# Two-layer trunk with pooling mixer, windowed attention and conv-gated feed-forward layers

A Trainium2 kernel in Tile, and a series of changes to it. Each change is traced through the code, then its result is given.

The kernel runs a pooling mixer, a feed-forward block, windowed attention with sinks and a second feed-forward block over three column chunks of 2, 3 and 3 blocks of 128. Most matmul operands are split into a rounded high half and a remainder, and `mm3` adds three products per weight block into one PSUM bank. Buffers come from one SBUF pool whose tags ("w", "raw", "lt", "h", "tmp", "acc0" to "acc2" and others) have a fixed number of slots, and from a PSUM pool with six "mm" and two "ln" banks. Attention is a software pipeline over 64 units: `att_s` at step n, `att_t` three steps later, `att_v` five steps later, with key/value projections and layer norms advanced as generators and output projections run as jobs beside it. Tile derives the semaphores from the tiles' access history, so every read waits for the writes that the code places before it.

## The inputs

The reference program's inputs, by name, type and shape:

~~~text
x_prompt: float32 [1, 1024, 1024]
x_sample: float32 [8, 1, 1024]
state_pool: float32 [1, 8, 15, 1024]
state_conv: float32 [2, 8, 2, 2816]
state_k_win: float32 [8, 128, 4, 64]
state_v_win: float32 [8, 128, 4, 64]
meta_tokens: float32 [16, 1024]
pool_w: float32 [1, 4, 256, 256]
pool_scale: float32 [1, 1024]
w_kv: float32 [1024, 512]
b_kv: float32 [512]
attn_w_q: float32 [1, 1024, 1024]
attn_b_q: float32 [1, 1024]
attn_sinks: float32 [1, 16]
attn_w_o: float32 [1, 1024, 1024]
attn_b_o: float32 [1, 1024]
ffn_w_in: float32 [2, 1024, 5632]
ffn_conv_w: float32 [2, 3, 2816]
ffn_conv_b: float32 [2, 2816]
ffn_w_out: float32 [2, 2816, 1024]
ln_mix_g: float32 [2, 1024]
ln_mix_b: float32 [2, 1024]
ln_ffn_g: float32 [2, 1024]
ln_ffn_b: float32 [2, 1024]
~~~

## The kernel

This version passes the check below.

~~~python
from contextlib import ExitStack, nullcontext
import concourse.bass as bass
import concourse.tile as tile
from concourse import mybir
from concourse._compat import with_exitstack
F32 = mybir.dt.float32
F32R = mybir.dt.float32r
AF = mybir.ActivationFunctionType
ALU = mybir.AluOpType
AX = mybir.AxisListType
P = 128
D = 1024
KT = D // P
SEQ = 1024
NMETA = 16
NS = 8
DFF = 2816
NF = DFF // P
ALPHA = 2.0 ** 0.5
EPS = 1e-5
NEG = -1e30
WINDOWS = (2, 4, 8, 16)
HALO = 16
CH = (2, 3, 3)
NCH = len(CH)
BLK0 = [sum(CH[:i]) for i in range(NCH)]
WP = [n * P for n in CH]
LEAD = [NMETA + NS] + [0] * (NCH - 1)
WX = [WP[i] + LEAD[i] for i in range(NCH)]
MOFF = NMETA - 2
NV = NS + 2
C_PSC = 0
C_LN = C_PSC + 8
C_CV = C_LN + 64
C_BQ = C_CV + 2 * 4 * NF
C_BK = C_BQ + 8
C_BO = C_BK + 2
NCOL = C_BO + 8
C_XS = 0
C_IC = C_XS + 8 * NS
C_SP = C_IC + 4 * NMETA
NCOL0 = C_SP + 4 * NS * 3
def r32(ap):
    return ap.bitcast(F32)
@with_exitstack
def trunk_kernel(ctx: ExitStack, tc: tile.TileContext, ins: dict, outs: dict):
    nc = tc.nc
    pool = ctx.enter_context(tc.tile_pool(name="sb", bufs=1))
    psum = ctx.enter_context(tc.tile_pool(name="ps", bufs=1, space=bass.MemoryType.PSUM))
    def bank(name, tag="mm"):
        return psum.tile([P, 512], F32, tag=tag, bufs=6 if tag == "mm" else 2, name=name)
    def tmp(shape, name, dt=F32):
        return pool.tile(shape, dt, tag="tmp", bufs=8, name=name)
    def ltmp(shape, name, dt=F32):
        return pool.tile(shape, dt, tag="lt", bufs=5, name=name)
    def tiny(shape, name):
        return pool.tile(shape, F32, tag="tiny", bufs=6, name=name)
    def hslot(shape, name, dt=F32R):
        return pool.tile(shape, dt, tag="h", bufs=12, name=name)
    cols = pool.tile([P, NCOL], F32, name="cols")
    ident = pool.tile([P, P], F32, name="ident")
    mask = pool.tile([P, 2, 256], F32, name="mask")
    nsink = pool.tile([P, 16], F32, name="nsink")
    sinkv = pool.tile([P, 2], F32, name="sinkv")
    ones = pool.tile([P, P], F32R, name="ones")
    epsc = pool.tile([P, 1], F32, name="epsc")
    cr = pool.tile([P, NF, NCH, 2], F32, name="carry")
    gs = pool.tile([P, NF, NS], F32, name="gs")
    pre = pool.tile([P, NF, NS], F32, name="pre")
    kb0 = pool.tile([P, 2, NMETA + NS], F32, name="kb0")
    q32 = pool.tile([P, 8, NV], F32, name="q32")
    def xh_tile(c, m, name, dt=F32R):
        return pool.tile([P, WX[c]], dt, tag=f"xh{c}_{m}", name=f"{name}{c}_{m}")
    xh = [[xh_tile(c, m, "xh") for m in range(KT)] for c in range(NCH)]
    xl = [pool.tile([P, KT, WX[c]], F32R, name=f"xl{c}") for c in range(NCH)]
    def col(i):
        return cols[:, i:i + 1]
    def load_w(src, name, tag="w", pieces=1, w=None):
        raw = pool.tile([P, 1024], F32, tag="raw", bufs=2, name=f"raw_{name}")
        nc.sync.dma_start(raw, src)
        if w is None:
            w = pool.tile([P, 2, 1024], F32R, tag=tag, bufs={"w": 4, "wo": 2}.get(tag, 1), name=f"w_{name}")
        n = 1024 // pieces
        for i in range(pieces):
            s = slice(i * n, (i + 1) * n)
            nc.scalar.copy(w[:, 0, s], raw[:, s])
            nc.gpsimd.tensor_tensor(w[:, 1, s], raw[:, s], r32(w[:, 0, s]), ALU.subtract)
        return w
    def mm3(out, wts, movs):
        n = len(wts)
        for k in range(n):
            (wh, wl), (mh, ml) = wts[k], movs[k]
            nc.tensor.matmul(out, lhsT=wh, rhs=mh, start=(k == 0), stop=False)
            nc.tensor.matmul(out, lhsT=wh, rhs=ml, start=False, stop=False)
            nc.tensor.matmul(out, lhsT=wl, rhs=mh, start=False, stop=(k == n - 1))
    def wparts(w, nk=KT):
        return [(w[:, 0, k * P:(k + 1) * P], w[:, 1, k * P:(k + 1) * P]) for k in range(nk)]
    def xparts(c, c0, c1):
        return [(xh[c][k][:, c0:c1], xl[c][:, k, c0:c1]) for k in range(KT)]
    def colsum(parts, W, name, on_pe, own=False, split=False, pairs=False, step=KT):
        ps = bank(f"ps_{name}", "ln")[:, :W]
        if on_pe:
            n = KT // 2 if pairs else KT
            for k in range(n):
                if pairs:
                    t = hslot([P, W], f"pr{k}_{name}", F32)
                    (nc.gpsimd if k < n // 2 else nc.vector).tensor_tensor(t, parts(2 * k), parts(2 * k + 1), ALU.add)
                else:
                    t = parts(k)
                nc.tensor.matmul(ps, lhsT=r32(ones), rhs=t, start=(k == 0), stop=(k == n - 1))
            return ps
        s = [None, None]
        for m in range(0, KT, 2):
            i = m // 2 % 2
            a, b = parts(m), parts(m + 1)
            eng = nc.vector if split and i else nc.gpsimd
            if s[i] is None:
                s[i] = a if own else ltmp([P, W], f"s{i}_{name}")
                eng.tensor_tensor(s[i], a, b, ALU.add)
            else:
                eng.tensor_tensor(s[i], s[i], a, ALU.add)
                eng.tensor_tensor(s[i], s[i], b, ALU.add)
            if (m + 2) % step == 0 and m + 2 < KT:
                yield
        s, s1 = s
        nc.gpsimd.tensor_tensor(s, s, s1, ALU.add)
        sh = ltmp([P, W], f"sh_{name}", F32R)
        sl = ltmp([P, W], f"sl_{name}", F32R)
        nc.scalar.copy(sh, s)
        nc.vector.tensor_tensor(sl, s, r32(sh), ALU.subtract)
        nc.tensor.matmul(ps, lhsT=ones, rhs=sh, start=True, stop=False)
        nc.tensor.matmul(ps, lhsT=ones, rhs=sl, start=False, stop=True)
        return ps
    def exp_tables():
        tc.keep_in_program_order(nc.scalar.preload_act_table_set("natural_log_exp_and_others"))
    marks = []
    def layer_norm(*args, **kw):
        for _ in ln_steps(*args, **kw):
            pass
    def ln_steps(z, W, lni, c, xo, name, out=None, on_pe=False, on_pool=(), lnexp=False, split=False, fin=False):
        again = isinstance(z, list)
        if not again:
            zt, z = z, [z[:, m, :] for m in range(KT)]
        mu = yield from colsum(lambda m: z[m], W, "mu" + name, on_pe, split=split, pairs=fin)
        yield
        def sq(m):
            zm = z[m]
            d = nc.vector.tensor_tensor(zm, zm, mu, ALU.subtract)
            if m == KT - 1:
                marks.append(d.ins)
            t = (hslot if fin else ltmp)([P, W], f"sq_{name}_{m}", F32)
            nc.scalar.activation(t, zm, AF.Square)
            return t
        var = yield from colsum(sq, W, "var" + name, on_pe, own=True, split=split, step=2 if again else KT)
        yield
        rstd = ltmp([P, W], f"rstd_{name}")
        if lnexp:
            nc.scalar.activation(rstd, var, AF.Ln, bias=epsc)
            nc.scalar.activation(rstd, rstd, AF.Exp, scale=-0.5)
        else:
            nc.scalar.activation(rstd, var, AF.Sqrt, bias=epsc)
            nc.vector.reciprocal(rstd, rstd)
        yield
        for m in range(KT):
            g, b = col(C_LN + 16 * lni + m), col(C_LN + 16 * lni + 8 + m)
            zm = z[m]
            y = ltmp([P, W], f"y_{name}_{m}") if again else zm
            if m in on_pool:
                nc.gpsimd.tensor_tensor(y, zm, rstd, ALU.mult)
                zm = y
                if again:
                    xh[c][m] = xh_tile(c, m, "xa")
                if fin:
                    nc.gpsimd.tensor_scalar(zm, zm, g, b, ALU.mult, ALU.add)
                else:
                    nc.scalar.activation(zm, zm, AF.Identity, bias=b, scale=g)
                if out is None:
                    h, l = xh[c][m][:, xo:xo + W], xl[c][:, m, xo:xo + W]
                    nc.scalar.copy(h, zm)
                    nc.gpsimd.tensor_tensor(l, zm, r32(h), ALU.subtract)
            else:
                nc.vector.scalar_tensor_tensor(y, zm, g, rstd, ALU.mult, ALU.mult)
                zm = y
                if again:
                    xh[c][m] = xh_tile(c, m, "xa")
                if out is not None:
                    nc.scalar.activation(zm, zm, AF.Identity, bias=b)
                else:
                    h, l = xh[c][m][:, xo:xo + W], xl[c][:, m, xo:xo + W]
                    nc.scalar.activation(h, zm, AF.Identity, bias=b)
                    nc.vector.scalar_tensor_tensor(l, zm, b, r32(h), ALU.add, ALU.subtract)
            if m % 2 == 1:
                if out is not None:
                    nc.sync.dma_start(out[:, m - 1:m + 1, :], zt[:, m - 1:m + 1, :])
                yield
    def acc_tile(c, W, name):
        return pool.tile([P, KT, W], F32, tag=f"acc{c}", name=name)
    def pool_raw(c, g):
        Wr = HALO + WP[c]
        r0 = NMETA + BLK0[c] * P
        raw = pool.tile([P, 2, Wr], F32, tag="wo" if g == 3 else "raw", bufs=2, name=f"praw{c}_{g}")
        nc.sync.dma_start(raw, ins["xq"][:, 2 * g:2 * g + 2, r0:r0 + Wr])
        return raw
    W0 = HALO + NMETA + WP[0]
    raw0 = pool.tile([P, KT, W0], F32, tag="acc1", name="raw0")
    pw = [hslot([P, 2, 2, P], f"pw{g}", F32) for g in range(4)]
    cols0 = ltmp([P, NCOL0], "cols0")
    spt = tmp([P, 4, NS, 15], "spt")
    for k0, k1 in ((0, 2), (6, 8)):
        nc.sync.dma_start(raw0[:, k0:k1], ins["xq"][:, k0:k1, :W0])
        if k0 == 0:
            nc.sync.dma_start(cols0, ins["cols0"])
            nc.sync.dma_start(pw[0], ins["pw"][:, :512])
            nc.sync.dma_start(pw[1], ins["pw"][:, 512:1024])
    nc.sync.dma_start(cols, ins["cols"])
    nc.sync.dma_start(raw0[:, 2:6], ins["xq"][:, 2:6, :W0])
    nc.sync.dma_start(spt, ins["sp"])
    nc.sync.dma_start(pw[2], ins["pw"][:, 1024:1536])
    nc.sync.dma_start(pw[3], ins["pw"][:, 1536:])
    xst = cols0[:, C_XS:C_XS + 8 * NS].rearrange("p (k s) -> p k s", s=NS)
    invc = cols0[:, C_IC:C_IC + 4 * NMETA].rearrange("p (g t) -> p g t", g=4)
    spl = cols0[:, C_SP:C_SP + 12 * NS].rearrange("p (k s r) -> p k s r", s=NS, r=3)
    nc.vector.memset(r32(ones), 1.0 / D)
    nc.vector.memset(epsc, EPS)
    def pool_chunk(c):
        W = WX[c]
        z = acc_tile(c, W, f"zp{c}")
        Ws = WP[c] + (NMETA if c == 0 else 0)
        p0 = HALO + Ws - WP[c]
        if c == 0:
            dsm = ltmp([P, KT, NS], "dsm")
        raws, curs, last = {}, {}, {}
        def sums(g):
            raws[g] = raw0[:, 2 * g:2 * g + 2, :] if c == 0 else pool_raw(c, g)
            for kk in range(2):
                k = 2 * g + kk
                mk = hslot if c and g == 3 else tmp
                bufs = [mk([P, HALO + Ws], f"pt{i}_{c}_{k}", F32) for i in range(1 if g == 0 else 2)]
                cur, sh, lo, i = raws[g][:, kk, :], 1, 0, 0
                while sh < WINDOWS[g]:
                    lo += sh
                    eng = nc.gpsimd if g == 3 or sh == 4 else nc.vector
                    eng.tensor_tensor(bufs[i][:, lo:], cur[:, lo:], cur[:, lo - sh:HALO + Ws - sh], ALU.add)
                    cur, sh, i = bufs[i], sh * 2, 1 - i
                curs[k] = cur
        def rest(g):
            w, raw = WINDOWS[g], raws[g]
            dt = hslot([P, 2, W], f"pd{c}_{g}", F32)
            ks = slice(2 * g, 2 * g + 2)
            for kk in range(2):
                x, cur = raw[:, kk, :], curs[2 * g + kk]
                if c == 0:
                    nc.vector.tensor_tensor(dt[:, kk, :NMETA], cur[:, HALO:HALO + NMETA], invc[:, g, :], ALU.mult)
                    nc.vector.tensor_tensor(dt[:, kk, :NMETA], dt[:, kk, :NMETA], x[:, HALO:HALO + NMETA], ALU.subtract)
                last[g] = nc.vector.scalar_tensor_tensor(dt[:, kk, LEAD[c]:], cur[:, p0:], 1.0 / w, x[:, p0:], ALU.mult, ALU.subtract).ins
            if c == 0:
                if w == 2:
                    nc.vector.tensor_tensor(dsm[:, ks], spl[:, ks, :, 2], xst[:, ks], ALU.add)
                else:
                    st = spl[:, ks] if g == 1 else spt[:, 2 * g - 4:2 * g - 2, :, 16 - w:]
                    nc.vector.tensor_reduce(dsm[:, ks], st, AX.X, ALU.add)
                    nc.vector.tensor_tensor(dsm[:, ks], dsm[:, ks], xst[:, ks], ALU.add)
                nc.vector.scalar_tensor_tensor(dt[:, :, NMETA:NMETA + NS], dsm[:, ks], 1.0 / w, xst[:, ks], ALU.mult, ALU.subtract)
            yield
            nc.scalar.mul(z[:, ks, LEAD[c]:], raw[:, :, p0:], ALPHA)
            if c == 0:
                nc.scalar.mul(z[:, ks, :NMETA], raw[:, :, HALO:HALO + NMETA], ALPHA)
                nc.scalar.mul(z[:, ks, NMETA:NMETA + NS], xst[:, ks], ALPHA)
            for e in range(2):
                m = 2 * g + e
                ps = bank(f"pp{c}_{m}")[:, :W]
                for kk in range(2):
                    nc.tensor.matmul(ps, lhsT=pw[g][:, kk, e, :], rhs=dt[:, kk, :], start=(kk == 0), stop=(kk == 1))
                nc.vector.scalar_tensor_tensor(z[:, m, :], ps, col(C_PSC + m), z[:, m, :], ALU.mult, ALU.add)
        sums(3)
        for g in range(4):
            with tc.issue_after(last[g - 1]) if c == 0 and g else nullcontext():
                if g < 3:
                    sums(g)
                r = rest(g)
                next(r)
            next(r, 0)
        return z
    def cvc(L, j, f):
        return C_CV + (L * 4 + j) * NF + f
    def ffn_pre(L):
        st = pool.tile([P, NF, 2, NS], F32, tag="tmp", bufs=8, name=f"st{L}")
        nc.sync.dma_start(st, ins["sc"][L])
        def bc(j):
            return cols[:, cvc(L, j, 0):cvc(L, j, 0) + NF].rearrange("p (f o) -> p f o", o=1).broadcast_to([P, NF, NS])
        nc.gpsimd.tensor_tensor(pre, st[:, :, 0, :], bc(0), ALU.mult)
        nc.gpsimd.tensor_tensor(pre, pre, bc(3), ALU.add)
        nc.gpsimd.tensor_tensor(st[:, :, 1, :], st[:, :, 1, :], bc(1), ALU.mult)
        nc.gpsimd.tensor_tensor(pre, pre, st[:, :, 1, :], ALU.add)
    def ffn(L, first_w):
        gx0 = [0 if L == 0 or c else MOFF for c in range(NCH)]
        ux0 = [0 if L == 0 or c else NMETA for c in range(NCH)]
        lead = [WX[c] - ux0[c] - WP[c] for c in range(NCH)]
        UW = [WX[c] - ux0[c] for c in range(NCH)]
        wg, wu = first_w
        hts, wos, acc = {}, {}, {}
        def ffn1(f, c, wg, wu):
            W, WG, n = UW[c], WX[c] - gx0[c], WP[c]
            pg = bank(f"pg{L}_{f}_{c}")[:, :WG]
            mm3(pg, wparts(wg), xparts(c, gx0[c], WX[c]))
            pu = bank(f"pu{L}_{f}_{c}")[:, :W]
            mm3(pu, wparts(wu), xparts(c, ux0[c], WX[c]))
            w0, w1, w2, b = (col(cvc(L, j, f)) for j in range(4))
            ct = tmp([P, W], f"c{L}_{f}_{c}")
            if c == 0 and L == 0:
                ns = NMETA + n
                g = tmp([P, 2 + ns], f"g{L}_{f}_{c}")
                nc.gpsimd.memset(g[:, 0:2], 0.0)
                nc.scalar.copy(g[:, 2:2 + NMETA], pg[:, :NMETA])
                nc.scalar.copy(gs[:, f, :], pg[:, NMETA:NMETA + NS])
                nc.scalar.copy(g[:, 2 + NMETA:], pg[:, NMETA + NS:])
                t1 = tmp([P, ns], f"t{L}_{f}_{c}")
                nc.gpsimd.tensor_scalar(t1, g[:, 0:ns], w0, b, ALU.mult, ALU.add)
                nc.vector.scalar_tensor_tensor(t1, g[:, 1:1 + ns], w1, t1, ALU.mult, ALU.add)
                nc.vector.scalar_tensor_tensor(ct[:, :NMETA], g[:, 2:2 + NMETA], w2, t1[:, :NMETA], ALU.mult, ALU.add)
                nc.vector.scalar_tensor_tensor(ct[:, NMETA + NS:], g[:, 2 + NMETA:], w2, t1[:, NMETA:], ALU.mult, ALU.add)
            else:
                ns = n
                g = tmp([P, 2 + n], f"g{L}_{f}_{c}")
                if c == 0:
                    nc.scalar.copy(g[:, 0:2], pg[:, 0:2])
                    nc.scalar.copy(gs[:, f, :], pg[:, 2:2 + NS])
                else:
                    nc.gpsimd.tensor_copy(g[:, 0:2], cr[:, f, c - 1, :])
                nc.scalar.copy(g[:, 2:], pg[:, WG - n:])
                cc = ct[:, lead[c]:]
                nc.gpsimd.tensor_scalar(cc, g[:, 0:n], w0, b, ALU.mult, ALU.add)
                nc.vector.scalar_tensor_tensor(cc, g[:, 1:1 + n], w1, cc, ALU.mult, ALU.add)
                nc.vector.scalar_tensor_tensor(cc, g[:, 2:], w2, cc, ALU.mult, ALU.add)
            nc.gpsimd.tensor_copy(cr[:, f, c, :], g[:, ns:ns + 2])
            if c == 0:
                nc.vector.scalar_tensor_tensor(ct[:, lead[0] - NS:lead[0]], gs[:, f, :], w2, pre[:, f, :], ALU.mult, ALU.add)
            nc.scalar.activation(ct, ct, AF.Silu)
            nc.vector.tensor_tensor(ct, ct, pu, ALU.mult)
            ht = hslot([P, 2, W], f"h{L}_{f}_{c}")
            nc.scalar.copy(ht[:, 0, :], ct)
            nc.vector.tensor_tensor(ht[:, 1, :], ct, r32(ht[:, 0, :]), ALU.subtract)
            hts[f, c] = ht
        def ffn2(gi, c):
            fs = (2 * gi, 2 * gi + 1)
            W = UW[c]
            if gi == 0:
                acc[c] = acc_tile(c, W, f"acc{L}_{c}")
            for m in range(KT):
                ps = bank(f"po{L}_{gi}_{c}_{m}")[:, :W]
                wts = [(wos[f][:, 0, m * P:(m + 1) * P], wos[f][:, 1, m * P:(m + 1) * P]) for f in fs]
                mm3(ps, wts, [(hts[f, c][:, 0, :], hts[f, c][:, 1, :]) for f in fs])
                a = acc[c][:, m, :]
                if gi == 0:
                    h, l = r32(xh[c][m][:, ux0[c]:]), r32(xl[c][:, m, ux0[c]:])
                    nc.vector.scalar_tensor_tensor(a, h, ALPHA, ps, ALU.mult, ALU.add)
                    nc.vector.scalar_tensor_tensor(a, l, ALPHA, a, ALU.mult, ALU.add)
                else:
                    nc.vector.tensor_tensor(a, a, ps, ALU.add)
        def ffn2_last(gi, c):
            f0, f1 = 2 * gi, 2 * gi + 1
            W, n, done = UW[c], 4, {}
            def part(m, f, start):
                if start:
                    done[m] = bank(f"po{L}_{gi}_{c}_{m}")[:, :W]
                ms = slice(m * P, (m + 1) * P)
                ht = hts[f, c]
                for i, (s, t) in enumerate(((0, 0), (0, 1), (1, 0))):
                    nc.tensor.matmul(done[m], lhsT=wos[f][:, s, ms], rhs=ht[:, t, :], start=(start and i == 0), stop=(not start and i == 2))
            for m in range(n):
                part(m, f0, True)
            for m in range(KT):
                if m >= n:
                    part(m, f0, True)
                part(m, f1, False)
                nc.vector.tensor_tensor(acc[c][:, m, :], acc[c][:, m, :], done[m], ALU.add)
        def ffn_ln(c):
            o0 = 0 if c == 0 else NS + BLK0[c] * P
            fin = L == 1 and c == NCH - 1
            return ln_steps(acc[c], UW[c], 2 * L + 1, c, ux0[c], f"f{L}{c}", out=outs["yT"][:, :, o0:o0 + UW[c]] if L == 1 else None,
                            on_pe=fin, on_pool=(6, 7), lnexp=c >= NCH - 2, split=True, fin=fin)
        def load_wo(f, tag="wo"):
            wos[f] = load_w(ins["wout"][L, f], f"wo{L}_{f}", tag)
        def load_in(f, tag="w"):
            return load_w(ins["win"][L, f], f"g{L}_{f}", tag), load_w(ins["win"][L, NF + f], f"u{L}_{f}", tag)
        win = {0: first_w, 1: load_in(1), 2: load_in(2, "wo")}
        for c in range(NCH):
            for f in range(3):
                ffn1(f, c, *win[f])
        win[3] = load_in(3)
        load_wo(0)
        load_wo(1)
        gi = 0
        for f in range(3, NF - 2):
            win[f + 1] = load_in(f + 1)
            for c in range(NCH):
                ffn1(f, c, *win[f])
            if f == 3 or f % 2 == 0:
                for c in range(NCH):
                    ffn2(gi, c)
                gi += 1
                load_wo(2 * gi)
                load_wo(2 * gi + 1)
        win[NF - 1] = load_in(NF - 1)
        lns = []
        for c in range(NCH):
            ffn1(NF - 2, c, *win[NF - 2])
            if c == 0:
                for cc in range(NCH):
                    ffn2(gi, cc)
                load_wo(NF - 2)
                load_wo(NF - 1)
            ffn1(NF - 1, c, *win[NF - 1])
            if c == NCH - 1:
                exp_tables()
                for _ in lns[0]:
                    if L == 1:
                        break
            ffn2_last(gi + 1, c)
            lns = lns + [ffn_ln(c)]
            if c == NCH - 2:
                for _ in range(2):
                    next(lns[-1])
            else:
                if L == 1 and c == NCH - 1:
                    next(lns[1])
                    next(lns[1])
                    with tc.issue_after(marks[-1]):
                        for _ in lns[0]:
                            pass
                for _ in lns[-1]:
                    pass
                lns = []
        nc.sync.dma_start(outs["ncp"][L], cr[:, :, NCH - 1, :])
        nc.sync.dma_start(outs["ncs"][L], gs)
    first = None
    exp_tables()
    for c in range(NCH):
        z = pool_chunk(c)
        layer_norm(z, WX[c], 0, c, 0, f"m0{c}", on_pe=(c < 2), on_pool=(6, 7), lnexp=True)
        if c == 1:
            first = (load_w(ins["win"][0, 0], "g0_0"), load_w(ins["win"][0, NF], "u0_0"))
            ffn_pre(0)
    for t, n in ((ident, "ident"), (mask, "mask"), (nsink, "sinkb")):
        nc.sync.dma_start(t, ins[n])
    nc.sync.dma_start(sinkv[:80], ins["sinkv"])
    nc.gpsimd.tensor_scalar(nsink, nsink, -1.0, None, ALU.mult)
    ffn(0, first)
    nc.sync.dma_start(outs["npp"], ins["xtail"])
    nc.sync.dma_start(outs["nps"][:, :14 * D], ins["spn"][:, D:])
    nc.sync.dma_start(outs["nps"][:, 14 * D:], ins["xsn"])
    nc.sync.dma_start(outs["nco"], ins["sco"])
    nc.sync.dma_start(outs["kold"], ins["kn"][:, 256:])
    nc.sync.dma_start(outs["vold"], ins["vn"][:, 256:])
    KS = [pool.tile([P, 2, 9 * P], F32R, tag="wo", bufs=2, name=f"KS{c}") for c in range(2)]
    V0 = pool.tile([P, 1 + CH[0], 2, 256], F32R, tag="acc0", name="V0")
    V1 = pool.tile([P, 8 - CH[0], 2, 256], F32R, tag="acc2", name="V1")
    def vblk(b):
        return V0[:, b] if b <= CH[0] else V1[:, b - 1 - CH[0]]
    bvb = hslot([P, 256], "bvb", F32)
    nc.sync.dma_start(bvb, ins["bv"])
    wk = [load_w(ins["wk"][i], f"wk{i}") for i in range(2)]
    wv = [load_w(ins["wv"][:, 1024 * i:1024 * (i + 1)], f"wv{i}") for i in range(2)]
    for i in range(2):
        nc.gpsimd.memset(r32(KS[i][:, :, :P]), 0.0)
    nc.gpsimd.memset(r32(V0[:, 0]), 0.0)
    def proj_k(c, i):
        ps = bank(f"pk{c}_{i}")[:, :WX[c]]
        mm3(ps, wparts(wk[i]), xparts(c, 0, WX[c]))
        b = col(C_BK + i)
        if c == 0:
            n0 = LEAD[0]
            nc.scalar.activation(kb0[:, i, :n0], ps[:, :n0], AF.Identity, bias=b)
        d0 = P + BLK0[c] * P
        segs = [(LEAD[c], WX[c], d0)] + ([(0, LEAD[0], 0)] if c == 0 else [])
        for a, e, o in segs:
            for hf in range(2):
                rs, os_ = slice(64 * hf, 64 * hf + 64), slice(64 - 64 * hf, 128 - 64 * hf)
                hi = KS[i][rs, hf, o:o + e - a]
                nc.scalar.activation(hi, ps[rs, a:e], AF.Identity, bias=b[rs])
                nc.vector.scalar_tensor_tensor(KS[i][os_, hf, o:o + e - a], ps[rs, a:e], b[rs], r32(hi), ALU.add, ALU.subtract)
        if c == NCH - 1:
            kt = tmp([P, P], f"kout{i}")
            nc.scalar.activation(kt, ps[:, WX[c] - P:], AF.Identity, bias=b)
            nc.sync.dma_start(outs["kp"][:, i, :], kt)
    vb0 = ltmp([P, 256], "vb0")
    def proj_v(c):
        blks = ([(0, 0, LEAD[0])] if c == 0 else []) + [(1 + BLK0[c] + j, LEAD[c] + j * P, P) for j in range(CH[c])]
        for bi, x0, M in blks:
            ps = bank(f"pv{bi}")
            n = 0
            for k in range(KT):
                w = wv[k // 4]
                ws = slice((k % 4) * 256, (k % 4 + 1) * 256)
                for xx, s in ((xh[c][k], 0), (xl[c][:, k], 0), (xh[c][k], 1)):
                    nc.tensor.matmul(ps[:M, :256], lhsT=xx[:, x0:x0 + M], rhs=w[:, s, ws], start=(n == 0), stop=(n == 3 * KT - 1))
                    n += 1
            v = vb0 if bi == 0 else tmp([P, 256], f"v{bi}")
            vt = vblk(bi)
            nc.vector.tensor_tensor(v[:M], ps[:M, :256], bvb[:M], ALU.add)
            nc.scalar.copy(vt[:M, 0, :], v[:M])
            nc.vector.tensor_tensor(vt[:M, 1, :], v[:M], r32(vt[:M, 0, :]), ALU.subtract)
            if bi == 8:
                nc.sync.dma_start(outs["vp"], v)
            yield
    O = {}
    class Q:
        def __init__(self, c, t, w):
            self.c, self.t, self.x0 = c, t, (MOFF if c == 0 else 0)
            self.W, self.n, self.done = WX[c] - self.x0, WP[c], 0
            self.ps = bank(f"pq{c}_{t}")[:, :self.W]
            self.q1 = hslot([P, 2, self.n], f"q1_{c}_{t}")
            self.q2 = hslot([P, 2, self.n], f"q2_{c}_{t}")
            self.w = w
        def slice(self, upto):
            mv = xparts(self.c, self.x0, WX[self.c])
            wt = wparts(self.w)
            for n in range(self.done, upto):
                k, i = divmod(n, 3)
                nc.tensor.matmul(self.ps, lhsT=wt[k][i // 2], rhs=mv[k][i % 2], start=(n == 0), stop=(n == 3 * KT - 1))
            self.done = upto
            if upto == 3 * KT:
                self.finish()
        def finish(self):
            ps, t = self.ps, self.t
            b = col(C_BQ + t)
            if self.c == 0:
                nc.scalar.activation(q32[:, t, :], ps[:, :NV], AF.Identity, bias=b)
            pq = ps[:, self.W - self.n:]
            for i in range(2):
                rs, os_ = slice(64 * i, 64 * i + 64), slice(64 - 64 * i, 128 - 64 * i)
                hi = self.q1[rs, i, :]
                nc.scalar.activation(hi, pq[rs], AF.Identity, bias=b[rs])
                nc.sync.dma_start(r32(self.q2[os_, i, :]), r32(hi))
            for i in range(2):
                rs, os_ = slice(64 * i, 64 * i + 64), slice(64 - 64 * i, 128 - 64 * i)
                hi, lo = self.q1[rs, i, :], self.q2[rs, i, :]
                nc.vector.scalar_tensor_tensor(lo, pq[rs], b[rs], r32(hi), ALU.add, ALU.subtract)
                nc.sync.dma_start(r32(self.q1[os_, i, :]), r32(lo))
    def att_s(u, q):
        c, t, j = u
        ps = bank(f"s{c}_{t}_{j}")
        e = tmp([P, 2, 257], f"e{c}_{t}_{j}")
        mx = tiny([P, 2, 2], f"mx{c}_{t}_{j}")
        kb = BLK0[c] + j
        for i in range(2):
            o = ps[:, 256 * i:256 * i + 256]
            kk = KS[t // 4][:, i, kb * P:kb * P + 256]
            nc.tensor.matmul(o, lhsT=q.q1[:, i, j * P:(j + 1) * P], rhs=kk, start=True, stop=False)
            nc.tensor.matmul(o, lhsT=q.q2[:, i, j * P:(j + 1) * P], rhs=kk, start=False, stop=True)
        ns = nsink[:, 2 * t:2 * t + 2]
        nc.gpsimd.tensor_copy(e[:, :, 256], ns)
        for i in range(2):
            nc.vector.tensor_tensor_reduce(e[:, i, :256], ps[:, 256 * i:256 * i + 256], mask[:, 0 if kb == 0 else 1, :], -0.125,
                                           ns[:, i:i + 1], ALU.add, ALU.min, mx[:, 0, i:i + 1])
            nc.scalar.activation(e[:, i, :], e[:, i, :], AF.Exp, bias=mx[:, 0, i:i + 1], scale=-1.0, accum_out=mx[:, 1, i:i + 1])
        nc.vector.reciprocal(mx[:, 1, :], mx[:, 1, :])
        for i in range(2):
            nc.vector.tensor_scalar(e[:, i, :256], e[:, i, :256], mx[:, 1, i:i + 1], None, ALU.mult)
        return e
    def att_t(u, e):
        c, t, j = u
        tp = bank(f"tp{c}_{t}_{j}")
        for k in range(2):
            for i in range(2):
                nc.tensor.transpose(out=tp[:, k * 256 + i * P:k * 256 + (i + 1) * P], in_=e[:, i, k * P:(k + 1) * P], identity=ident)
        ph, pl = (ring[:, k, :] for k in next(slots))
        nc.scalar.copy(ph, tp)
        nc.vector.tensor_tensor(pl, tp, r32(ph), ALU.subtract)
        return ph, pl
    def att_v(u, ph, pl):
        c, t, j = u
        kb = BLK0[c] + j
        vs = slice((t // 4) * P, (t // 4 + 1) * P)
        if j == 0:
            O[c, t] = hslot([P, 2, WP[c] + (NV if c == 0 else 0)], f"o{c}_{t}")
        o = O[c, t]
        av = bank(f"av{c}_{t}_{j}")[:, :256]
        n = 0
        for k in range(2):
            V = vblk(kb + k)
            for s, p_ in ((0, ph), (0, pl), (1, ph)):
                nc.tensor.matmul(av, lhsT=V[:, s, vs], rhs=p_[:, k * 256:(k + 1) * 256], start=(n == 0), stop=(n == 5))
                n += 1
        a = (NV if c == 0 else 0) + j * P
        parts = [(slice(64 * i, 64 * i + 64), av[64 * i:64 * i + 64, i * P:(i + 1) * P]) for i in range(2)]
        for rs, src in parts:
            nc.scalar.copy(o[rs, 0, a:a + P], src)
        for rs, src in parts:
            nc.vector.tensor_tensor(o[rs, 1, a:a + P], src, r32(o[rs, 0, a:a + P]), ALU.subtract)
    def load_state(i):
        kv = pool.tile([P, 2, NS, P], F32, tag="w", bufs=4, name=f"kv{i}")
        nc.sync.dma_start(kv[:, 0], ins["kst"][i])
        nc.sync.dma_start(kv[:, 1], ins["vst"][i])
        nc.gpsimd.tensor_copy(kv[:, 0, :, 0], kb0[:, i, NMETA:NMETA + NS])
        nc.sync.dma_start(kv[0:1, 1, :, :], vb0[NMETA:NMETA + NS, i * P:(i + 1) * P])
        return kv
    def att_virtual(i, kv):
        NR = NV * 8
        kst, vst = kv[:, 0], kv[:, 1]
        qb = tmp([P, NV, 8], f"qb{i}")
        nc.gpsimd.memset(qb, 0.0)
        for hf in range(2):
            rs = slice(64 * hf, 64 * hf + 64)
            nc.vector.tensor_copy(qb[rs, :, 4 * hf:4 * hf + 4], q32[rs, 4 * i:4 * i + 4, :].rearrange("p g v -> p v g"))
        yield
        ps = bank(f"vs{i}")
        vmask = tmp([P, P], f"vmask{i}")
        nc.sync.dma_start(vmask[:NR], ins["vmask"])
        nc.tensor.matmul(ps[:NMETA, :16], lhsT=kb0[:, i, :NMETA], rhs=qb[:, :2, :], start=True, stop=True)
        for v in range(2, NV):
            nc.tensor.matmul(ps[:, v * 8:v * 8 + 8], lhsT=kst[:, v - 2, :], rhs=qb[:, v, :], start=True, stop=True)
        st = tmp([P, NR], f"vst{i}")
        nc.gpsimd.memset(st[:, :16], 0.0)
        nc.vector.tensor_copy(st[:NMETA, :16], ps[:NMETA, :16])
        nc.vector.tensor_copy(st[:, 16:], ps[:, 16:NR])
        yield
        tp = bank(f"vt{i}")
        nc.tensor.transpose(out=tp[:NR, :P], in_=st, identity=ident)
        e = tmp([P, P], f"ve{i}")
        mx = tiny([P, 4], f"vm{i}")
        sk = sinkv[:NR, i:i + 1]
        nc.vector.tensor_tensor_reduce(e[:NR], tp[:NR, :P], vmask[:NR], 0.125, sk, ALU.add, ALU.max, mx[:NR, 0:1])
        nc.gpsimd.tensor_scalar(mx[:NR, 1:2], mx[:NR, 0:1], -1.0, None, ALU.mult)
        nc.scalar.activation(e[:NR], e[:NR], AF.Exp, bias=mx[:NR, 1:2], accum_out=mx[:NR, 2:3])
        nc.scalar.activation(mx[:NR, 3:4], sk, AF.Exp, bias=mx[:NR, 1:2])
        nc.gpsimd.tensor_tensor(mx[:NR, 2:3], mx[:NR, 2:3], mx[:NR, 3:4], ALU.add)
        nc.vector.reciprocal(mx[:NR, 2:3], mx[:NR, 2:3])
        nc.vector.tensor_scalar(e[:NR], e[:NR], mx[:NR, 2:3], None, ALU.mult)
        yield
        tp2 = bank(f"vt2{i}")
        nc.tensor.transpose(out=tp2[:, :NR], in_=e[:NR], identity=ident[:NR, :NR])
        pt = tmp([P, NR], f"vp{i}")
        nc.vector.tensor_copy(pt, tp2[:, :NR])
        yield
        av = bank(f"vav{i}")
        nc.tensor.matmul(av[:, :16], lhsT=vb0[:NMETA, i * P:(i + 1) * P], rhs=pt[:NMETA, :16], start=True, stop=True)
        for v in range(2, NV):
            nc.tensor.matmul(av[:, v * 8:v * 8 + 8], lhsT=vst[:, v - 2, :], rhs=pt[:, v * 8:v * 8 + 8], start=True, stop=True)
        avr = av[:, :NR].rearrange("p (v g) -> p v g", g=8)
        for g in range(4):
            for hf in range(2):
                rs = slice(64 * hf, 64 * hf + 64)
                o = O[0, 4 * i + g]
                nc.scalar.copy(o[rs, 0, :NV], avr[rs, :, 4 * hf + g])
                nc.vector.tensor_tensor(o[rs, 1, :NV], avr[rs, :, 4 * hf + g], r32(o[rs, 0, :NV]), ALU.subtract)
    def o_weights(c, half, mp):
        return load_w(ins["wo"][half, mp], f"wo_{c}_{half}_{mp}", pieces=2)
    def o_piece(c, half, m, w, z):
        x0 = MOFF if c == 0 else 0
        W = WX[c] - x0
        ps = bank(f"pz{c}_{half}_{m}", "ln")[:, :W]
        o = (m % 2) * 512
        wts = [(w[:, 0, o + k * P:o + (k + 1) * P], w[:, 1, o + k * P:o + (k + 1) * P]) for k in range(4)]
        mm3(ps, wts, [(O[c, 4 * half + t][:, 0, :], O[c, 4 * half + t][:, 1, :]) for t in range(4)])
        if half == 0:
            y = tmp([P, W], f"zx{c}_{m}")
            nc.scalar.activation(y, r32(xh[c][m][:, x0:]), AF.Identity, bias=col(C_BO + m), scale=ALPHA)
            nc.vector.scalar_tensor_tensor(y, r32(xl[c][:, m, x0:]), ALPHA, y, ALU.mult, ALU.add)
            z.append(xh_tile(c, m, "z", F32)[:, :W])
            nc.vector.tensor_tensor(z[m], y, ps, ALU.add)
        else:
            nc.vector.tensor_tensor(z[m], z[m], ps, ALU.add)
    def later_kv():
        vals = (None for c in range(1, NCH) for _ in proj_v(c))
        next(vals)
        yield
        for i in range(2):
            proj_k(2, i)
            yield
        for _ in vals:
            yield
    for i in range(2):
        proj_k(0, i)
    for _ in proj_v(0):
        pass
    for i in range(2):
        proj_k(1, i)
    heads = [(c, t) for c in range(NCH) for t in range(8)]
    ring = pool.tile([P, 6, 512], F32R, tag="acc1", name="ring")
    slots = iter([(k, k + 1) for _ in range(64) for k in (4, 0, 2)])
    early = ring[:, :4, :].rearrange("p (a b) c -> p a (b c)", a=2)
    wq = {0: load_w(ins["wq"][0], "wq0", pieces=2, w=early)}
    qs = {heads[0]: Q(0, 0, wq[0])}
    qs[heads[0]].slice(24)
    fill = later_kv()
    next(fill)
    nc.sync.dma_start(outs["knew"], kb0[:, :, NMETA:NMETA + NS])
    nc.sync.dma_start(outs["vnew"], vb0[NMETA:NMETA + NS, :])
    exp_tables()
    LAG_T, LAG_V = 3, 5
    units = [(c, t, j) for c, t in heads for j in range(CH[c])]
    es, pts, side, jobs = {}, {}, [], []
    for c in range(NCH):
        base = units.index((c, 0, 0))
        for half, at in ((0, base + 6 * CH[c] + 3), (1, base + 8 * CH[c] + LAG_V)):
            jobs += [(at + m, c, half, m) for m in range(KT)]
    wo, za, lns = {}, {}, []
    def want_wo(i):
        if i < len(jobs) and jobs[i][1:] not in wo:
            _, c, half, m = jobs[i]
            w = o_weights(c, half, m // 2)
            wo[c, half, m], wo[c, half, m + 1] = w, w
    def run_job(i):
        _, c, half, m = jobs[i]
        if (half, m) == (0, 0):
            za[c] = []
        o_piece(c, half, m, wo[c, half, m], za[c])
        if (half, m) == (1, KT - 1):
            lns.append(ln_steps(za[c], WX[c] - (MOFF if c == 0 else 0), 2, c, MOFF if c == 0 else 0, f"m1{c}", lnexp=True, on_pool=(1, 3, 5, 7)))
    ji = 0
    for n in range(len(units) + LAG_V + 1):
        if n < len(units):
            c, t, j = units[n]
            h = heads.index((c, t))
            if h + 1 < len(heads):
                nc_, nt_ = heads[h + 1]
                if j == 0:
                    wq[h + 1] = load_w(ins["wq"][nt_], f"wq{h + 1}", pieces=2, w=early if h == 0 else None)
                    qs[nc_, nt_] = Q(nc_, nt_, wq[h + 1])
                if c == 0 and j == 0 and t in (3, 5):
                    kv = load_state(t // 4)
                qs[nc_, nt_].slice(24 * (j + 1) // CH[c])
            if c == 0 and j == 0 and t in (3, 7):
                side.append((n, att_virtual(t // 4, kv)))
            es[n] = att_s(units[n], qs[c, t])
        if 0 <= n - LAG_T < len(units):
            pts[n - LAG_T] = att_t(units[n - LAG_T], es.pop(n - LAG_T))
        if 0 <= n - LAG_V < len(units):
            att_v(units[n - LAG_V], *pts.pop(n - LAG_V))
        next(fill, 0)
        if n % 3 == 0:
            for g in lns:
                next(g, 0)
        for n0, g in list(side):
            if (n - n0 < 3 or n - n0 >= LAG_V + 1) and next(g, 0) == 0:
                side.remove((n0, g))
        if ji < len(jobs) and n >= jobs[ji][0] - 3:
            want_wo(ji)
        if ji < len(jobs) and n >= jobs[ji][0]:
            want_wo(ji + 1)
            want_wo(ji + 2)
            run_job(ji)
            ji += 1
    first = None
    while ji < len(jobs):
        want_wo(ji)
        want_wo(ji + 2)
        if ji == len(jobs) - 4:
            first = (load_w(ins["win"][1, 0], "g1_0"), load_w(ins["win"][1, NF], "u1_0"))
        run_job(ji)
        ji += 1
    for g in lns:
        for _ in g:
            pass
    ffn_pre(1)
    ffn(1, first)
_OUTS = {
    "yT": (P, KT, NS + SEQ), "npp": (15, D), "nps": (NS, 15 * D), "ncp": (2, P, NF, 2), "ncs": (2, P, NF, NS),
    "nco": (2 * NS, DFF), "kold": (NS, 127 * 256), "vold": (NS, 127 * 256), "kp": (P, 2, P), "vp": (P, 256),
    "knew": (P, 2, NS), "vnew": (NS, 256),
}
def _lay_out(inputs):
    import numpy as np
    a = {k: np.asarray(v) for k, v in inputs.items()}
    f = np.float32
    o = {}
    def fm(x):
        return x.T.reshape(-1, P, x.shape[0]).transpose(1, 0, 2)
    xp, xs, meta = a["x_prompt"][0], a["x_sample"][:, 0], a["meta_tokens"]
    o["xq"] = fm(np.concatenate([np.zeros((HALO, D), f), meta, xp], 0))
    sp = a["state_pool"][0]
    spf = sp.reshape(NS, 15, KT, P).transpose(3, 2, 0, 1)
    o["sp"] = spf[:, 4:]
    o["spn"] = sp.reshape(NS, 15 * D)
    o["xsn"] = xs
    o["xtail"] = xp[-15:]
    o["sc"] = a["state_conv"].reshape(2, NS, 2, NF, P).transpose(0, 4, 3, 2, 1)
    o["sco"] = a["state_conv"][:, :, 1].reshape(2 * NS, DFF)
    o["kst"] = a["state_k_win"].transpose(2, 3, 0, 1).reshape(2, P, NS, P)
    o["vst"] = a["state_v_win"].reshape(NS, P, 2, P).transpose(2, 1, 0, 3)
    o["kn"] = a["state_k_win"].reshape(NS, P * 256)
    o["vn"] = a["state_v_win"].reshape(NS, P * 256)
    o["pw"] = a["pool_w"][0].reshape(4, 2, P, 256).transpose(2, 0, 1, 3).reshape(P, 2048)
    wkv = a["w_kv"]
    o["wk"] = wkv[:, :256].reshape(KT, P, 2, P).transpose(2, 1, 0, 3).reshape(2, P, 1024)
    o["wv"] = wkv[:, 256:].reshape(KT, P, 256).transpose(1, 0, 2).reshape(P, 2048)
    wq = a["attn_w_q"][0].reshape(KT, P, 2, 2, 4, 64)
    o["wq"] = wq.transpose(2, 4, 1, 0, 3, 5).reshape(8, P, 1024)
    wo = a["attn_w_o"][0].reshape(2, 2, 4, 64, KT, P)
    wo = wo.transpose(0, 4, 1, 3, 2, 5).reshape(2, 4, 2, P, 4, P)
    o["wo"] = wo.transpose(0, 1, 3, 2, 4, 5).reshape(2, 4, P, 1024)
    o["win"] = a["ffn_w_in"].reshape(2, KT, P, 2 * NF, P).transpose(0, 3, 2, 1, 4).reshape(2, 2 * NF, P, 1024)
    o["wout"] = a["ffn_w_out"].reshape(2, NF, P, 1024)
    bq = a["attn_b_q"][0].reshape(2, 2, 4, 64).transpose(1, 3, 0, 2).reshape(P, 8)
    def pc(v):
        return v.reshape(-1, P).T
    parts = [pc(a["pool_scale"][0])]
    for L in range(2):
        parts += [pc(a["ln_mix_g"][L]), pc(a["ln_mix_b"][L]), pc(a["ln_ffn_g"][L]), pc(a["ln_ffn_b"][L])]
    for L in range(2):
        parts += [pc(a["ffn_conv_w"][L, j]) for j in range(3)] + [pc(a["ffn_conv_b"][L])]
    parts += [bq, pc(a["b_kv"][:256]), pc(a["attn_b_o"][0])]
    o["cols"] = np.concatenate(parts, 1)
    o["bv"] = np.broadcast_to(a["b_kv"][256:], (P, 256))
    sk = a["attn_sinks"][0].reshape(2, 2, 4)
    o["sinkb"] = np.broadcast_to(sk.transpose(0, 2, 1).reshape(16), (P, 16))
    o["sinkv"] = np.broadcast_to(sk.reshape(2, 8).T[None], (NV, 8, 2)).reshape(NV * 8, 2)
    i, j = np.arange(P)[:, None], np.arange(P)[None, :]
    cur = j <= i
    first = (j < NMETA) & (j - NMETA > i - P)
    m = np.stack([np.concatenate([first, cur], 1), np.concatenate([j > i, cur], 1)], 1)
    o["mask"] = np.where(m, f(0), f(NEG))
    vm = np.ones((NV, 8, P), bool)
    vm[0] = np.arange(P) < NMETA - 1
    vm[1] = np.arange(P) < NMETA
    o["vmask"] = np.where(vm.reshape(NV * 8, P), f(0), f(NEG))
    t = np.arange(NMETA) + 1
    invc = np.broadcast_to(np.stack([f(1) / np.minimum(w, t).astype(f) for w in WINDOWS]).reshape(1, -1), (P, 4 * NMETA))
    o["cols0"] = np.concatenate([fm(xs).reshape(P, -1), invc, spf[:, :4, :, 12:].reshape(P, -1)], 1)
    o["ident"] = np.eye(P, dtype=f)
    return {k: np.ascontiguousarray(v) for k, v in o.items()}
def kernel(**inputs):
    import numpy as np
    import concourse.bacc as _bacc
    from concourse.bass_utils import run_bass_kernel_spmd as _run
    nc = _bacc.Bacc("TRN2", target_bir_lowering=False, num_devices=1, dynamic_dma_scratch_size=1024)
    arrays = _lay_out(inputs)
    ins = {k: nc.dram_tensor(f"in_{k}", v.shape, F32, kind="ExternalInput").ap() for k, v in arrays.items()}
    outs = {k: nc.dram_tensor(f"out_{k}", s, F32, kind="ExternalOutput").ap() for k, s in _OUTS.items()}
    with tile.TileContext(nc, schedule_with_timeline_sim=True) as tc:
        trunk_kernel(tc, ins, outs)
    res = _run(nc, [{f"in_{k}": v for k, v in arrays.items()}], core_ids=[0]).results[0]
    r = {k: res[f"out_{k}"] for k in _OUTS}
    y = r["yT"].transpose(2, 1, 0).reshape(NS + SEQ, D)
    ncp = r["ncp"].transpose(0, 3, 2, 1).reshape(2, 1, 2, DFF)
    ncn = r["ncs"].transpose(0, 3, 2, 1).reshape(2, NS, 1, DFF)
    nco = r["nco"].reshape(2, NS, 1, DFF)
    kp = r["kp"].transpose(2, 1, 0).reshape(1, P, 4, 64)
    vp = r["vp"].reshape(1, P, 4, 64)
    knew = r["knew"].transpose(2, 1, 0).reshape(NS, 1, 4, 64)
    vnew = r["vnew"].reshape(NS, 1, 4, 64)
    return (
        np.ascontiguousarray(y[NS:].reshape(1, SEQ, D)), np.ascontiguousarray(y[:NS].reshape(NS, 1, D)),
        r["npp"].reshape(1, 1, 15, D), r["nps"].reshape(1, NS, 15, D),
        np.ascontiguousarray(ncp), np.concatenate([nco, ncn], 2),
        np.ascontiguousarray(kp), vp,
        np.concatenate([r["kold"].reshape(NS, 127, 4, 64), knew], 1),
        np.concatenate([r["vold"].reshape(NS, 127, 4, 64), vnew], 1),
    )
~~~

## The check

Each version is built for the chip and then run in the instruction-level simulator with its race detector on. The run must end, and the outputs must be finite and agree with the reference within bounds. A version can fail by a data race (a PSUM bank conflict among them), a semaphore race, a deadlock, NaN or inf, wrong values, a read of memory that it has not written, or a refusal by the build. The simulator fills memory that was never written with NaN and refuses most reads of bytes that still belong to an earlier tile. Tile gives a tile its slot at its first write; tiles of one tag take their slots in the order in which the code first writes them, while other ready work may be reordered; a deadlock over slots is found when the kernel is built.

## Change 1, to the kernel above

~~~diff
--- before.py
+++ after.py
@@ -662,13 +662,13 @@
         else:
             nc.vector.tensor_tensor(z[m], z[m], ps, ALU.add)
     def later_kv():
-        vals = (None for c in range(1, NCH) for _ in proj_v(c))
-        next(vals)
+        for _ in proj_v(1):
+            pass
         yield
         for i in range(2):
             proj_k(2, i)
             yield
-        for _ in vals:
+        for _ in proj_v(2):
             yield
     for i in range(2):
         proj_k(0, i)
~~~

The change makes later_kv run all of proj_v(1) before its first yield, then proj_k(2, i), then proj_v(2) one block per yield, in place of the single generator vals. Two things are to be checked: whether every block of V0 and V1 that att_v reads is still written before that read, and whether the "w" slots of wk and wv can be released when the later wq tiles need them.

`vblk` puts blocks 0 to 2 in `V0` and 3 to 8 in `V1`. `proj_v(0)` writes 0, 1 and 2 ahead of the loop. The first `next(fill)` now runs `proj_v(1)` whole, blocks 3, 4 and 5, and the fill calls at n = 2, 3 and 4 write 6, 7 and 8. `att_v` lags its unit by five: unit (1,0,0) is number 16, so block 3 is first read at n = 21, and unit (2,0,0) is number 40, so block 6 is first read at n = 45. Every block is written earlier in the code than its read.

The four "w" slots hold wk0, wk1, wv0 and wv1. `wq[1]` lies in `early` and takes none; `wq[2]`, at n = 2, is the next claimant. `proj_k(2, 0)` and `proj_k(2, 1)`, the last readers of wk0 and wk1, run at n = 0 and n = 1, so `wq[2]` and `wq[3]` (n = 4) find slots. Block 8, the last reader of wv0 and wv1, runs at n = 4, ahead of `wq[4]` and `kv` at n = 6. Each claim depends only on readers placed before it, so no circle forms.

Verdict: it passes the check.

Result: the version passed the check.

## Change 2, on top of change 1

~~~diff
--- before.py
+++ after.py
@@ -85,6 +85,24 @@
             s = slice(i * n, (i + 1) * n)
             nc.scalar.copy(w[:, 0, s], raw[:, s])
             nc.gpsimd.tensor_tensor(w[:, 1, s], raw[:, s], r32(w[:, 0, s]), ALU.subtract)
+        return w
+    halves = tc.dram_tile([12, P, 2, 1024], F32, name="halves")
+    def split_ahead():
+        srcs = [ins["wk"][i] for i in range(2)] + [ins["wv"][:, 1024 * i:1024 * (i + 1)] for i in range(2)]
+        srcs += [ins["wo"][i // 4, i % 4] for i in range(8)]
+        for i, src in enumerate(srcs):
+            for a, e in ((0, 384), (384, 768), (768, 1024)):
+                lo = ltmp([P, e - a], f"sl{i}_{a}", F32R)
+                nc.sync.dma_start(r32(lo), src[:, a:e])
+                hi = ltmp([P, e - a], f"sh{i}_{a}", F32R)
+                nc.scalar.copy(hi, r32(lo))
+                nc.gpsimd.tensor_tensor(lo, r32(lo), r32(hi), ALU.subtract)
+                nc.sync.dma_start(halves[i][:, 0, a:e], r32(hi))
+                nc.sync.dma_start(halves[i][:, 1, a:e], r32(lo))
+                yield
+    def load_halves(i, name):
+        w = pool.tile([P, 2, 1024], F32R, tag="w", bufs=4, name=f"w_{name}")
+        nc.sync.dma_start(r32(w), halves[i])
         return w
     def mm3(out, wts, movs):
         n = len(wts)
@@ -292,6 +310,7 @@
         nc.gpsimd.tensor_tensor(pre, pre, bc(3), ALU.add)
         nc.gpsimd.tensor_tensor(st[:, :, 1, :], st[:, :, 1, :], bc(1), ALU.mult)
         nc.gpsimd.tensor_tensor(pre, pre, st[:, :, 1, :], ALU.add)
+    silu = []
     def ffn(L, first_w):
         gx0 = [0 if L == 0 or c else MOFF for c in range(NCH)]
         ux0 = [0 if L == 0 or c else NMETA for c in range(NCH)]
@@ -335,7 +354,7 @@
             nc.gpsimd.tensor_copy(cr[:, f, c, :], g[:, ns:ns + 2])
             if c == 0:
                 nc.vector.scalar_tensor_tensor(ct[:, lead[0] - NS:lead[0]], gs[:, f, :], w2, pre[:, f, :], ALU.mult, ALU.add)
-            nc.scalar.activation(ct, ct, AF.Silu)
+            silu.append(nc.scalar.activation(ct, ct, AF.Silu).ins)
             nc.vector.tensor_tensor(ct, ct, pu, ALU.mult)
             ht = hslot([P, 2, W], f"h{L}_{f}_{c}")
             nc.scalar.copy(ht[:, 0, :], ct)
@@ -391,10 +410,14 @@
         load_wo(0)
         load_wo(1)
         gi = 0
+        ahead = split_ahead() if L == 0 else iter(())
         for f in range(3, NF - 2):
             win[f + 1] = load_in(f + 1)
             for c in range(NCH):
                 ffn1(f, c, *win[f])
+                if c or f > 15:
+                    with tc.issue_after(silu[-1]):
+                        next(ahead, 0)
             if f == 3 or f % 2 == 0:
                 for c in range(NCH):
                     ffn2(gi, c)
@@ -459,8 +482,8 @@
         return V0[:, b] if b <= CH[0] else V1[:, b - 1 - CH[0]]
     bvb = hslot([P, 256], "bvb", F32)
     nc.sync.dma_start(bvb, ins["bv"])
-    wk = [load_w(ins["wk"][i], f"wk{i}") for i in range(2)]
-    wv = [load_w(ins["wv"][:, 1024 * i:1024 * (i + 1)], f"wv{i}") for i in range(2)]
+    wk = [load_halves(i, f"wk{i}") for i in range(2)]
+    wv = [load_halves(2 + i, f"wv{i}") for i in range(2)]
     for i in range(2):
         nc.gpsimd.memset(r32(KS[i][:, :, :P]), 0.0)
     nc.gpsimd.memset(r32(V0[:, 0]), 0.0)
@@ -645,6 +668,8 @@
                 nc.scalar.copy(o[rs, 0, :NV], avr[rs, :, 4 * hf + g])
                 nc.vector.tensor_tensor(o[rs, 1, :NV], avr[rs, :, 4 * hf + g], r32(o[rs, 0, :NV]), ALU.subtract)
     def o_weights(c, half, mp):
+        if c == NCH - 1:
+            return load_halves(4 + 4 * half + mp, f"wo_{c}_{half}_{mp}")
         return load_w(ins["wo"][half, mp], f"wo_{c}_{half}_{mp}", pieces=2)
     def o_piece(c, half, m, w, z):
         x0 = MOFF if c == 0 else 0
~~~

The change adds split_ahead, which writes split copies of wk, wv and wo to the DRAM tile halves during the first ffn, and load_halves, which reads them back. Two things are to be checked: whether the calls under `if c or f > 15` advance split_ahead through all its pieces, and whether each load_halves read is ordered after the DMAs that write its entry of halves.

`split_ahead` walks twelve sources in three pieces each, 36 yields. The loop has f = 3 to 19. `if c or f > 15` admits c = 1 and 2 for all seventeen values, 34 calls, and c = 0 for f = 16 to 19, four more. The 38 calls exceed 36, and the surplus two take the default of `next(ahead, 0)`. The column ranges 0:384, 384:768 and 768:1024 cover all 1024 columns in both planes, so each entry is complete.

The writes and the reads of `halves` are all issued from `nc.sync`. The Trainium skill's page "DMA: Bandwidth & Descriptors" says that a shared queue does not order two DMAs and that the full completion increment does. `halves` is a Tile tile, so Tile records each write and makes a later overlapping read wait for its semaphore. The earliest read, `wk = [load_halves(i, f"wk{i}") for i in range(2)]`, stands after `ffn(0, first)`, where the last piece is issued. Every entry is therefore landed before it is loaded.

Verdict: it passes the check.

Result: the version passed the check.

## Change 3, to the kernel above

~~~diff
--- before.py
+++ after.py
@@ -531,7 +531,7 @@
                 rs, os_ = slice(64 * i, 64 * i + 64), slice(64 - 64 * i, 128 - 64 * i)
                 hi = self.q1[rs, i, :]
                 nc.scalar.activation(hi, pq[rs], AF.Identity, bias=b[rs])
-                nc.sync.dma_start(r32(self.q2[os_, i, :]), r32(hi))
+                nc.scalar.dma_start(r32(self.q2[os_, i, :]), r32(hi))
             for i in range(2):
                 rs, os_ = slice(64 * i, 64 * i + 64), slice(64 - 64 * i, 128 - 64 * i)
                 hi, lo = self.q1[rs, i, :], self.q2[rs, i, :]
~~~

The change issues the DMA that copies hi into the other partition half of self.q2 from nc.scalar instead of nc.sync. Two things are to be checked: whether that DMA waits for completion of the activation that writes hi on the same engine, and whether both halves of q2 have landed before att_s uses it as lhsT.

`hi` is `self.q1[rs, i, :]`, written by `nc.scalar.activation(hi, pq[rs], ...)`, and the moved DMA reads it. Tile records that write and puts a wait for the activation's completion before the DMA. The Trainium skill's page "DMA: Bandwidth & Descriptors" states that such a wait is carried out by the issuing sequencer before dispatch. The awaited activation stands earlier on the same engine and needs nothing behind the DMA, so the wait ends. Both sides are viewed through `r32`, so this is a plain copy without a cast, which the ACT queue may issue.

For each i, `q2[:, i, :]` has two writers: `nc.vector.scalar_tensor_tensor(lo, ...)` fills the 64 partitions `rs`, and the DMA fills the other 64, `os_`. `att_s` reads all 128 with `lhsT=q.q2[:, i, j * P:(j + 1) * P]`. It stands after `slice(24)` has called `finish`, so Tile makes that matmul wait for the vector write and for the DMA's full increment of 16. Both halves have landed before the read.

Verdict: it passes the check.

Result: the version passed the check.

## Change 4, on top of change 2

~~~diff
--- before.py
+++ after.py
@@ -482,8 +482,8 @@
         return V0[:, b] if b <= CH[0] else V1[:, b - 1 - CH[0]]
     bvb = hslot([P, 256], "bvb", F32)
     nc.sync.dma_start(bvb, ins["bv"])
-    wk = [load_halves(i, f"wk{i}") for i in range(2)]
-    wv = [load_halves(2 + i, f"wv{i}") for i in range(2)]
+    wk = [load_w(ins["wk"][i], f"wk{i}") for i in range(2)]
+    wv = [load_w(ins["wv"][:, 1024 * i:1024 * (i + 1)], f"wv{i}") for i in range(2)]
     for i in range(2):
         nc.gpsimd.memset(r32(KS[i][:, :, :P]), 0.0)
     nc.gpsimd.memset(r32(V0[:, 0]), 0.0)
~~~

The change loads wk and wv with load_w from the inputs again, while o_weights for the last chunk still reads halves and split_ahead is left as it was. Two things are to be checked: whether the "raw" and "w" slots that load_w takes here become free without a circular wait, and whether the entries of halves from index 4 on still hold the wo pieces that o_weights asks for.

Each `load_w` call takes a "raw" tile, of which there are two, and a "w" tile, of which there are four. A "raw" tile is released after its `nc.scalar.copy` and its `nc.gpsimd.tensor_tensor`, and beyond the loaded data these need only the "w" slot. Before wk0, the four "w" slots belong to `win[NF - 2]` and `win[NF - 1]`, last read by `ffn1(NF - 2, 2)` and `ffn1(NF - 1, 2)` inside `ffn(0, first)`. Those matmuls stand earlier in the code and wait on nothing from here, so wk0 to wv1 get their slots and the two "raw" slots turn over. Afterwards `proj_k(2, 0)` and `proj_k(2, 1)` run at n = 0 and 1, releasing wk0 and wk1 before `wq[2]` at n = 2.

`srcs` still begins with four sources for wk and wv, so `ins["wo"][i // 4, i % 4]` is entry 4 + i. `load_halves(4 + 4 * half + mp, ...)` has i = 4 * half + mp, which is `ins["wo"][half, mp]`. The 34 + 4 = 38 calls cover all 36 pieces, so entries 4 to 11 are complete when chunk 2 reads them; entries 0 to 3 are merely unread.

Verdict: it passes the check.

Result: the version passed the check.

## Change 5, on top of change 3

~~~diff
--- before.py
+++ after.py
@@ -85,6 +85,26 @@
             s = slice(i * n, (i + 1) * n)
             nc.scalar.copy(w[:, 0, s], raw[:, s])
             nc.gpsimd.tensor_tensor(w[:, 1, s], raw[:, s], r32(w[:, 0, s]), ALU.subtract)
+        return w
+    halves = tc.dram_tile([20, P, 2, 1024], F32, name="halves")
+    OWK, OWV, OWQ, OWO = 0, 2, 4, 12
+    def split_ahead():
+        srcs = [ins["wk"][i] for i in range(2)] + [ins["wv"][:, 1024 * i:1024 * (i + 1)] for i in range(2)]
+        srcs += [ins["wq"][i] for i in range(8)] + [ins["wo"][i // 4, i % 4] for i in range(8)]
+        for i, src in enumerate(srcs):
+            for a, e in ((0, 384), (384, 768), (768, 1024)):
+                lo = ltmp([P, e - a], f"sl{i}_{a}", F32R)
+                nc.scalar.dma_start(r32(lo), src[:, a:e])
+                hi = ltmp([P, e - a], f"sh{i}_{a}", F32R)
+                nc.scalar.copy(hi, r32(lo))
+                nc.gpsimd.tensor_tensor(lo, r32(lo), r32(hi), ALU.subtract)
+                nc.scalar.dma_start(halves[i][:, 0, a:e], r32(hi))
+                nc.scalar.dma_start(halves[i][:, 1, a:e], r32(lo))
+                yield
+    def load_halves(i, name, tag="w", w=None):
+        if w is None:
+            w = pool.tile([P, 2, 1024], F32R, tag=tag, bufs={"w": 4, "wo": 2}[tag], name=f"w_{name}")
+        nc.sync.dma_start(r32(w), halves[i])
         return w
     def mm3(out, wts, movs):
         n = len(wts)
@@ -391,6 +411,7 @@
         load_wo(0)
         load_wo(1)
         gi = 0
+        ahead = split_ahead() if L == 0 else iter(())
         for f in range(3, NF - 2):
             win[f + 1] = load_in(f + 1)
             for c in range(NCH):
@@ -398,6 +419,7 @@
             if f == 3 or f % 2 == 0:
                 for c in range(NCH):
                     ffn2(gi, c)
+                    next(ahead, 0)
                 gi += 1
                 load_wo(2 * gi)
                 load_wo(2 * gi + 1)
@@ -459,8 +481,8 @@
         return V0[:, b] if b <= CH[0] else V1[:, b - 1 - CH[0]]
     bvb = hslot([P, 256], "bvb", F32)
     nc.sync.dma_start(bvb, ins["bv"])
-    wk = [load_w(ins["wk"][i], f"wk{i}") for i in range(2)]
-    wv = [load_w(ins["wv"][:, 1024 * i:1024 * (i + 1)], f"wv{i}") for i in range(2)]
+    wk = [load_halves(OWK + i, f"wk{i}") for i in range(2)]
+    wv = [load_halves(OWV + i, f"wv{i}") for i in range(2)]
     for i in range(2):
         nc.gpsimd.memset(r32(KS[i][:, :, :P]), 0.0)
     nc.gpsimd.memset(r32(V0[:, 0]), 0.0)
@@ -536,7 +558,7 @@
                 rs, os_ = slice(64 * i, 64 * i + 64), slice(64 - 64 * i, 128 - 64 * i)
                 hi, lo = self.q1[rs, i, :], self.q2[rs, i, :]
                 nc.vector.scalar_tensor_tensor(lo, pq[rs], b[rs], r32(hi), ALU.add, ALU.subtract)
-                nc.sync.dma_start(r32(self.q1[os_, i, :]), r32(lo))
+                nc.scalar.dma_start(r32(self.q1[os_, i, :]), r32(lo))
     def att_s(u, q):
         c, t, j = u
         ps = bank(f"s{c}_{t}_{j}")
@@ -645,7 +667,7 @@
                 nc.scalar.copy(o[rs, 0, :NV], avr[rs, :, 4 * hf + g])
                 nc.vector.tensor_tensor(o[rs, 1, :NV], avr[rs, :, 4 * hf + g], r32(o[rs, 0, :NV]), ALU.subtract)
     def o_weights(c, half, mp):
-        return load_w(ins["wo"][half, mp], f"wo_{c}_{half}_{mp}", pieces=2)
+        return load_halves(OWO + 4 * half + mp, f"wo_{c}_{half}_{mp}")
     def o_piece(c, half, m, w, z):
         x0 = MOFF if c == 0 else 0
         W = WX[c] - x0
@@ -680,7 +702,7 @@
     ring = pool.tile([P, 6, 512], F32R, tag="acc1", name="ring")
     slots = iter([(k, k + 1) for _ in range(64) for k in (4, 0, 2)])
     early = ring[:, :4, :].rearrange("p (a b) c -> p a (b c)", a=2)
-    wq = {0: load_w(ins["wq"][0], "wq0", pieces=2, w=early)}
+    wq = {0: load_halves(OWQ, "wq0", w=early)}
     qs = {heads[0]: Q(0, 0, wq[0])}
     qs[heads[0]].slice(24)
     fill = later_kv()
@@ -716,7 +738,7 @@
             if h + 1 < len(heads):
                 nc_, nt_ = heads[h + 1]
                 if j == 0:
-                    wq[h + 1] = load_w(ins["wq"][nt_], f"wq{h + 1}", pieces=2, w=early if h == 0 else None)
+                    wq[h + 1] = load_halves(OWQ + nt_, f"wq{h + 1}", w=early if h == 0 else None)
                     qs[nc_, nt_] = Q(nc_, nt_, wq[h + 1])
                 if c == 0 and j == 0 and t in (3, 5):
                     kv = load_state(t // 4)
~~~

The change writes split copies of wk, wv, wq and wo to the DRAM tile halves during the first ffn, reads them through load_halves, and moves the q1 copy of lo to nc.scalar. Two things are to be checked: whether the next(ahead, 0) calls beside ffn2 suffice to write all twenty entries of halves, and whether nc.sync reads of halves are ordered after the nc.scalar DMAs that write them.

`split_ahead` has twenty sources of three pieces, so 60 advances are needed. `next(ahead, 0)` stands in the `for c in range(NCH)` loop under `if f == 3 or f % 2 == 0`. With f from 3 to 19 that test admits 3, 4, 6, 8, 10, 12, 14, 16 and 18, nine values, and three chunks give 27 calls. Twenty-seven pieces complete entries 0 to 8; entries 9 to 19 are never written.

The tile `halves` is tracked by Tile, so an `nc.sync` read waits for the `nc.scalar` DMAs that wrote the same bytes. That serves the reads of entries 0 to 3 for wk and wv, of 4 for `wq[0]`, and of 5 to 8 for `wq[1]` to `wq[4]`. At n = 8, unit (0,4,0), the loop calls `load_halves(OWQ + nt_, ...)` with `nt_` = 5, which is entry 9. No writer exists to wait for, and the whole entry is the simulator's NaN fill. The wo entries, from 12 on, are missing too, but `want_wo` first asks for one at n = 12, so wq5 is met first.

Verdict: it produces NaN or inf.

Result: the version produced NaN or inf.

~~~text
NonfiniteError: halves_102 has 262144 nan elements, 100%
~~~

## Change 6, to the kernel above

~~~diff
--- before.py
+++ after.py
@@ -536,7 +536,7 @@
                 rs, os_ = slice(64 * i, 64 * i + 64), slice(64 - 64 * i, 128 - 64 * i)
                 hi, lo = self.q1[rs, i, :], self.q2[rs, i, :]
                 nc.vector.scalar_tensor_tensor(lo, pq[rs], b[rs], r32(hi), ALU.add, ALU.subtract)
-                nc.sync.dma_start(r32(self.q1[os_, i, :]), r32(lo))
+                nc.scalar.dma_start(r32(self.q1[os_, i, :]), r32(lo))
     def att_s(u, q):
         c, t, j = u
         ps = bank(f"s{c}_{t}_{j}")
~~~

The change issues the DMA that copies lo into the other partition half of self.q1 from nc.scalar instead of nc.sync. Two things are to be checked: whether that DMA waits for the nc.vector instruction that writes lo without a circular wait between the two engines, and whether both halves of q1 have landed before the att_s matmuls read them.

`lo` is `self.q2[rs, i, :]`, written by `nc.vector.scalar_tensor_tensor(lo, pq[rs], b[rs], r32(hi), ...)`, so the moved DMA makes the ACT sequencer wait for that vector instruction. The vector instruction needs the PSUM bank `pq`, filled by the matmuls of `slice`, and `hi`, written by `nc.scalar.activation`. Both activations, for i = 0 and i = 1, stand in the first loop of `finish`, ahead of both moved DMAs in the second. ACT therefore waits on VectorE, and the matmuls and activations which that vector instruction waits on all stand before the moved DMAs in the code; the chain has no return edge.

For each i, `q1[:, i, :]` receives `hi` in partitions `rs` from the activation and `lo` in partitions `os_` from the DMA, 64 partitions each. `att_s` reads all 128 through `lhsT=q.q1[:, i, j * P:(j + 1) * P]`, after `slice(24)` has traced `finish`. Tile tracks both writes to the tile, so the matmul waits for the activation and for the DMA's full increment, whichever queue issued it. The operand is complete when it is loaded.

Verdict: it passes the check.

Result: the version passed the check.

## Change 7, to the kernel above

~~~diff
--- before.py
+++ after.py
@@ -668,7 +668,7 @@
         for i in range(2):
             proj_k(2, i)
             yield
-        for _ in vals:
+        for _ in proj_v(2):
             yield
     for i in range(2):
         proj_k(0, i)
~~~

The change makes the last loop of later_kv iterate over proj_v(2) instead of over the remainder of vals, which has been advanced once. Two things are to be checked: whether wv0 and wv1 are last read early enough for their "w" slots to pass to later tiles, and whether every block of V1 that att_v reads is written by some proj_v step.

`proj_v` reads `wv[k // 4]` for k = 0 to 7 in every block, so wv0 and wv1 are held until the last block. The fill now runs block 3 before the loop, `proj_k(2, 0)` and `proj_k(2, 1)` at n = 0 and 1, and blocks 6, 7 and 8 at n = 2, 3 and 4. `wq[2]` and `wq[3]` take the slots of wk0 and wk1, and wv0 and wv1 are free before `wq[4]` and `kv` at n = 6. The "w" slots pass on in order.

`next(vals)` advances `proj_v(1)` by one block, bi = 3, and `vals` is never advanced again. Blocks 4 and 5, `V1[:, 1]` and `V1[:, 2]`, have no other writer. `V1` sits in the single "acc2" slot that `acc[2]` of `ffn(0, first)` held, 12288 bytes per partition in both cases, so those bytes still belong to the old accumulator.

Unit (1,0,0) reads blocks 2 and 3. Unit (1,0,1), number 17, has kb = 3, and at n = 22 `att_v` reads `vblk(4)` as `lhsT`. That read touches the earlier tile's bytes; a chip would take stale accumulator values as V.

Verdict: it reads memory that it has not written, or goes out of bounds.

Result: the version read memory that it had not written, or went out of bounds.

~~~text
RuntimeError: Attempt to read data for sbuf tensor V1_7655 (id: 555) accessed memory that's potentially conflicting with
  - acc0_2_1639 (line 197, id: 218)
~~~
